# A change to a kernel

A Trainium2 kernel in Tile. Each change is traced through the code before it is run; then its result is given, and at the end why.

## The inputs

From the reference program:

~~~python
D_MODEL = 1024
BATCH = 1
SEQ = 1024
DEPTH = 1
MEM_LEN = 256
DIFF_HEADS = 8
DIFF_HEAD_DIM = 64
DIFF_WIDTH = DIFF_HEADS * 2 * DIFF_HEAD_DIM
Q_BLOCK = 128
RET_HEADS = 4
RET_KEY_DIM = 128
RET_VAL_DIM = 256
RET_QK_WIDTH = RET_HEADS * RET_KEY_DIM
RET_WIDTH = RET_HEADS * RET_VAL_DIM
RET_CHUNK = 128
LRU_WIDTH = D_MODEL
LRU_BLOCKS = 8
LRU_BLOCK_W = LRU_WIDTH // LRU_BLOCKS
CONV_WIDTH = 4
LRU_C = 8.0
N_BRANCH = 3
XA_HEADS = 4
XA_HEAD_DIM = 128
XA_WIDTH = XA_HEADS * XA_HEAD_DIM
D_FF = 4 * D_MODEL
IN_WIDTHS = (DIFF_WIDTH, DIFF_WIDTH, DIFF_WIDTH, RET_QK_WIDTH, RET_QK_WIDTH, RET_WIDTH, RET_WIDTH, LRU_WIDTH, LRU_WIDTH, N_BRANCH * D_MODEL)
IN_COLS = 3 * DIFF_WIDTH + 2 * RET_QK_WIDTH + 2 * RET_WIDTH + 2 * LRU_WIDTH + N_BRANCH * D_MODEL
kernel_name = 'hybrid_diffattn_retention_rglru_gated'
~~~

The reference program's inputs, by name, type and shape:

~~~text
x: float32 [1, 1024, 1024]
mem: float32 [1, 256, 1024]
norm_mix: float32 [1, 1024]
w_in: float32 [1, 1024, 11264]
diff_lq1: float32 [1, 64]
diff_lk1: float32 [1, 64]
diff_lq2: float32 [1, 64]
diff_lk2: float32 [1, 64]
diff_subln: float32 [1, 128]
lru_conv_w: float32 [1, 4, 1, 1024]
lru_conv_b: float32 [1, 1024]
lru_wa: float32 [1, 8, 128, 128]
lru_ba: float32 [1, 1024]
lru_wx: float32 [1, 8, 128, 128]
lru_bx: float32 [1, 1024]
lru_lambda: float32 [1, 1024]
w_branch: float32 [1, 3, 1024, 1024]
w_out: float32 [1, 1024, 1024]
norm_xattn: float32 [1, 1024]
norm_mem: float32 [1, 1024]
xa_wq: float32 [1, 1024, 512]
xa_wkv: float32 [1, 1024, 1024]
xa_wo: float32 [1, 512, 1024]
norm_mlp: float32 [1, 1024]
mlp_w1: float32 [1, 1024, 4096]
mlp_w2: float32 [1, 4096, 1024]
norm_final: float32 [1024]
~~~

## The kernel

This version passes the check below. Parts that the changes do not touch are left out, as marked.

~~~python
import itertools
from contextlib import ExitStack
import numpy as np
import concourse.bass as bass
import concourse.tile as tile
from concourse import mybir
F32 = mybir.dt.float32
F32R = mybir.dt.float32r
AF = mybir.ActivationFunctionType
ALU = mybir.AluOpType
AX = mybir.AxisListType
PSUM = bass.MemoryType.PSUM
DRAM = bass.MemoryType.DRAM
P = 128
S = 1024
D = 1024
KT = 8
HB = 512
# ... lines 19 to 31 left out
        self.hi, self.lo = hi, lo
    def __getitem__(self, key):
        return Split(self.hi[key], self.lo[key])
class Kernel:
    def __init__(self, tc, a, out, ctx):
        self.tc, self.nc, self.a, self.out, self.ctx = tc, tc.nc, a, out, ctx
        self.last, self.put_off = {}, []
        self.sp = self.sps = None
    def mm3(self, ps, lhs, rhs, start, stop, **kw):
        nc = self.nc
        nc.tensor.matmul(ps, lhsT=lhs.hi, rhs=rhs.hi, start=start, stop=False, **kw)
        nc.tensor.matmul(ps, lhsT=lhs.hi, rhs=rhs.lo, start=False, stop=False, **kw)
        nc.tensor.matmul(ps, lhsT=lhs.lo, rhs=rhs.hi, start=False, stop=stop, **kw)
    def mmk(self, ps, pairs, onto=False):
# ... lines 46 to 53 left out
    def after(self, key, ins):
# ... lines 55 to 59 left out
        self.last[key] = ins
    def weight(self, unit, kts, pool=None, tag="w", wbufs=2, dst=None, lo=None):
        st = self.stage.tile([P, D], F32, tag="st", name="st")
        self.after("wdma", self.nc.sync.dma_start(st, unit))
        w = dst
        if dst is None:
            w = (pool or self.wpool).tile([P, 2, D], F32R, tag=tag, name=tag, bufs=None if pool is None else wbufs)
        s = Split(w[:, 0, :], w[:, 1, :])
        self.after("wsplit", self.split(s, st, lo or self.nc.gpsimd))
        return Split(*[p.rearrange("p (k c) -> p k c", k=kts) for p in (s.hi, s.lo)])
# ... lines 70 to 72 left out
    def norm_rows(self, xt, gain, work, bufs=2):
        nc = self.nc
        xs = work.tile([P, D], F32, tag="xs", name="xs", bufs=bufs)
        ss = self.small.tile([P, 1], F32, tag="ss", name="ss", bufs=4)
        nc.scalar.activation(xs, xt, AF.Square, accum_out=ss)
        rs = self.small.tile([P, 1], F32, tag="rs", name="rs", bufs=4)
        self.rstd(rs, ss, 1.0 / D, 1e-6)
        self.norm_ins = nc.vector.scalar_tensor_tensor(xs, xt, rs, gain, op0=ALU.mult, op1=ALU.mult)
        return xs
    def rows_T(self, xs, dst, psum, key=None):
        for q in range(2):
            tp = psum.tile([P, 4, P], F32, tag="tp", name="tp", bufs=2)
            for k in range(4):
                kt = 4 * q + k
                self.nc.tensor.transpose(tp[:, k, :], xs[:, kt * P:(kt + 1) * P], self.ident)
# ... lines 88 to 90 left out
    def later(self, f=None, depth=1):
        if f is not None:
            self.put_off.append(f)
        while len(self.put_off) > (depth if f is not None else max(0, len(self.put_off) - 1)):
            self.put_off.pop(0)()
            if f is None:
                break
# ... lines 98 to 101 left out
    def setup(self):
# ... lines 103 to 106 left out
        self.wpool = ctx.enter_context(tc.tile_pool(name="wpool", bufs=4))
        self.dram = ctx.enter_context(tc.tile_pool(name="dram", bufs=1, space=DRAM))
        self.ps = ctx.enter_context(tc.tile_pool(name="ps", bufs=2, space=PSUM))
        dr = lambda n, shape: self.dram.tile(shape, F32, name=n)
        self.orT, self.odT, self.olT = dr("orT", [D, S]), dr("odT", [D, S]), dr("olT", [D, S])
        self.rows = dr("rows", [16, HB])
        self.onT, self.hTs = dr("onT", [D, S]), dr("hTs", [4, P, 4, HB])
        self.acc = [dr(f"acc{i}", [D, S]) for i in range(3)]
        self.oTs = [dr(f"oTs{i}", [4, P, 4, HB]) for i in range(3)]
        self.gsp = dr("gsp", [3 * D, S])
        self.h1 = self.dram.tile([8, 7, P, 2, HB], F32, name="h1")
        self.x2, self.x3 = dr("x2", [S, D]), dr("x3", [S, D])
# ... lines 119 to 129 left out
        for _ in range(3):
# ... lines 131 to 151 left out
    def softplus(self):
        nc, sm = self.nc, self.const
        lam8 = self.vec[:, V_LAM:V_LAM + 8]
        t = [sm.tile([P, 8], F32, name=f"sp{i}") for i in range(4)]
# ... lines 156 to 176 left out
    def norm_x(self, work):
        nc = self.nc
        self.hT = [[self.block(self.slotA) for _ in range(2)] for _ in range(2)]
        for st in range(8):
# ... lines 181 to 187 left out
            xs = self.norm_rows(xt, g, work)
            if st == 0:
                self.after("first", self.norm_ins)
                yield
            self.rows_T(xs, [b[:, :, c:c + P] for b in self.hT[st // 4]], self.rps, "wsplit" if st == 0 else None)
# ... lines 193 to 196 left out
    def ret_proj(self, h, n, c):
# ... lines 198 to 200 left out
        ps = self.ps.tile([P, HB], F32, tag="mm", name="psq")
# ... lines 202 to 213 left out
        nc.vector.scalar_tensor_tensor(c["v"].lo, ps[:, 256:512], w, f32(c["v"].hi), op0=ALU.mult, op1=ALU.subtract)
# ... lines 215 to 227 left out
    def ret_state(self, h, n, c):
        nc, rp = self.nc, self.rp
        sps = self.rps.tile([P, P], F32, tag="s", name="sps")
        self.mm3(sps, c["kT"], c["qT"], True, True)
        sm = rp.tile([P, P], F32, tag="sm", name="sm", bufs=2)
        nc.vector.tensor_tensor(sm, sps, self.tril, op=ALU.mult)
# ... lines 234 to 274 left out
    def ret_weights(self, h, pool, *lo, us=range(4)):
        lo = lo or [self.nc.gpsimd]
        w = [self.weight(self.a["w_ret"][h, u], 2, *((pool, "wr") if u < 2 else ()), lo=lo[u % len(lo)]) for u in us]
        self.wn = w if 0 in us else self.wn + w
    def retention(self, pool):
        nc = self.nc
        stages = [self.ret_proj, self.ret_trans, self.ret_state, self.ret_out, self.ret_store]
        cs = [(h, n, {}) for h in range(4) for n in range(8)]
        def step(t):
            for k, f in enumerate(stages):
                if 0 <= t - k < len(cs):
                    f(*cs[t - k])
        with pool("nx") as work:
            rows = self.norm_x(work)
            next(rows)
            lo = (nc.vector, nc.vector)
            self.ret_weights(0, self.rp, *lo, us=range(1))
            self.after("first", self.lo_ins)
            next(rows)
            self.ret_weights(0, self.rp, *lo, us=range(1, 3))
            next(rows)
            self.ret_weights(0, self.rp, *lo, us=range(3, 4))
            self.ret_consts()
            for t in range(6):
                next(rows)
                step(t)
        with pool("hs") as hp:
            for t in range(6, len(cs) + len(stages) - 1):
# ... lines 303 to 309 left out
    def h_sums(self, kt, half, hp):
# ... lines 311 to 314 left out
        T1, T2, T3, T4, x = (t[:, i, :] for i in range(5))
        part = lambda h, q: [f32(p) for p in (self.hT[h][q].hi[:, kt, c], self.hT[h][q].lo[:, kt, c])]
        B11, B21, B12, B22 = part(0, 0), part(0, 1), part(1, 0), part(1, 1)
        tt = lambda o, a, b, op=ALU.subtract: v.tensor_tensor(o, a, b, op=op)
        for o, a, b in ((T1, B12, B11), (T3, B22, B12)):
# ... lines 320 to 322 left out
        for o, a, b in ((T2, B22, T1), (T4, B21, T2)):
# ... lines 324 to 336 left out
    def diff_v(self, pr):
        wv = [self.weight(self.a["w_dv"][pr, u], 4) for u in range(2)]
        vs = [self.ap.tile([P, 2, 8, P], F32R, tag="v", name="vd", bufs=3) for _ in range(2)]
        vs = [Split(v[:, 0], v[:, 1]) for v in vs]
        self.vd[2 * pr], self.vd[2 * pr + 1] = vs
        for sp in range(4):
            ps = self.ps.tile([P, 2, 2, P], F32, tag="mm", name="psv")
            for j in range(2):
                self.mmk(ps[:, j].rearrange("p a b -> p (a b)"),
                         [(self.hs(2 * sp + j, kt), wv[kt // 4][:, kt % 4, :]) for kt in range(KT)])
            for e in range(2):
                self.split(vs[e][:, 2 * sp:2 * sp + 2, :], ps[:, :, e, :])
            yield
    def diff_qk(self, h):
# ... lines 351 to 355 left out
        for half in range(2):
# ... lines 357 to 360 left out
            for c, (x, y) in enumerate(((lower, upper), (upper, lower))):
# ... lines 362 to 365 left out
        for half in range(2):
# ... lines 367 to 370 left out
            for c, (x, y) in enumerate(((lower, upper), (upper, lower))):
# ... lines 372 to 375 left out
    def diff_scores(self, h, i):
# ... lines 377 to 380 left out
        scs = [aps.tile([P, 2 * HB], F32, tag="sc", name="sc", bufs=2) for _ in range(2)]
        cols = slice((i % 4) * P, (i % 4 + 1) * P)
        qt = q[i // 4]
        for b in range((n + HB - 1) // HB):
            e = min(HB, n - b * HB)
            for c, sc in enumerate(scs):
                nc.tensor.matmul(sc[:, b * HB:b * HB + e], lhsT=qt[:, c, cols], rhs=k[b][:, c, 0:e], start=True, stop=False)
            for c, sc in enumerate(scs):
                x = slice(64 * c, 64 * c + 64)
                nc.tensor.matmul(sc[:, b * HB:b * HB + e], lhsT=qt[x, 2, cols], rhs=k[b][x, c, 0:e], start=False, stop=True)
        for sc in scs:
# ... lines 392 to 394 left out
            p = ap.tile([P, S], F32, tag="p", name="p", bufs=5)
# ... lines 396 to 404 left out
    def diff_trans(self, h, j):
        aT = []
        for g in range(j + 1):
# ... lines 408 to 413 left out
            blocks = [(0, 2 * g), (1, 2 * g)] + ([(1, 2 * g + 1)] if g == j else [(0, 2 * g + 1), (1, 2 * g + 1)])
            for b, (qi, kb) in enumerate(blocks):
# ... lines 416 to 418 left out
            self.split(t[:, 0:len(blocks), :], tp[:, 0:len(blocks), :])
            aT.append(t)
        self.aTd = aT
    def diff_av(self, h, j):
# ... lines 423 to 433 left out
        for x, (s, l, r) in enumerate(ops):
            self.mm3(self.oTd[:, s], l, r, x == 0, x == len(ops) - 1)
    def diff_out(self, h, half):
# ... lines 437 to 445 left out
        nc.tensor.matmul(ms, lhsT=self.onesr, rhs=s2.lo, start=False, stop=True)
# ... lines 447 to 457 left out
        row = self.rows[2 * h + half:2 * h + half + 1, :]
# ... lines 459 to 471 left out
    def attention(self):
        self.vd, self.qkd, self.am = {}, {}, {}
        for _ in self.diff_v(0):
            pass
        rest = [self.diff_qk(0)]
        for _ in range(3):
            next(rest[0])
# ... lines 479 to 482 left out
        def out(h, half):
            outs.append(self.diff_out(h, half))
            next(outs[-1], 0)
        def advance():
            outs[:] = [f for f in outs if next(f, 0) != 0]
        for h in range(8):
# ... lines 489 to 496 left out
            fill = [f for f, n in fill for _ in range(n)]
# ... lines 498 to 504 left out
            for i in range(8):
                advance()
                self.diff_scores(h, i)
                if i in at:
                    next(fill.pop(0), 0)
# ... lines 510 to 513 left out
        for f in late:
            f()
            if f is late[-1]:
                for g in fill:
                    next(g, 0)
            next(self.hp)
        while outs:
            advance()
    def lru_weights(self, n, sp):
        st = sp.tile([P, 2, P], F32, tag="lws", name="lws")
        t = sp.tile([P, 2, 2, P], F32R, tag="lw", name="lw")
        s = Split(t[:, 0], t[:, 1])
        for i, k in enumerate(("w_la", "w_lx")):
# ... lines 527 to 529 left out
    def lru_conv(self, n, c, sp):
        nc, lx = self.nc, c["lx"]
        col = lambda base, t=0: self.vec[:, base + 8 * t + n:base + 8 * t + n + 1]
        xc = c["xc"] = sp.tile([P, S], F32, tag="xc", name="xc")
        nc.vector.tensor_scalar(xc, lx[:, 0:S], col(V_CW, 0), col(V_CB), op0=ALU.mult, op1=ALU.add)
        for t in range(1, 4):
            nc.vector.scalar_tensor_tensor(xc, lx[:, t:t + S], col(V_CW, t), xc, op0=ALU.mult, op1=ALU.add)
    def lru_split(self, c):
        xs = self.wpool.tile([P, 2, S], F32R, tag="w", name="xcs")
        c["xs"] = Split(xs[:, 0, :], xs[:, 1, :])
        self.after("wsplit", self.split(c["xs"], c["xc"]))
    def lru_gate(self, n, c, sp, last):
        nc = self.nc
        col = lambda base: self.vec[:, base + n:base + n + 1]
        if not last:
            c["lw"] = self.lru_weights(n, sp)
            c["r"], c["g"] = (sp.tile([P, S], F32, tag=t, name=t) for t in "rg")
        xc, gy, xs, r, g = (c[k] for k in ("xc", "gy", "xs", "r", "g"))
        dst, w, vb = (g, c["lw"][1], V_BX) if last else (r, c["lw"][0], V_BA)
        for half in range(2):
            sl = slice(half * HB, (half + 1) * HB)
            ps = self.ps.tile([P, HB], F32, tag="mm", name="psr")
            self.mm3(ps, w, xs[:, sl], True, True)
            nc.scalar.activation(dst[:, sl], ps, AF.Sigmoid, bias=col(vb))
        if not last:
# ... lines 555 to 562 left out
        nc.vector.tensor_tensor(gy, gy, g, op=ALU.mult)
        nc.sync.dma_start(self.olT[n * P:(n + 1) * P, :], gy)
    def l4(self, sp):
        return sp.tile([P, S], F32, tag="l4", name="l4", bufs=3)
    def h_products(self):
        nc, v, a = self.nc, self.nc.vector, self.a
        H = {"B11": self.hT[0][0], "B21": self.hT[0][1], "B22": self.hT[1][1]}
        self.sf = self.slotA.tile([P, 8, HB], F32, tag="s", name="sf")
        self.n_units = 0
        jobs = [("rg", n) for n in range(4)] + [("gate", n) for n in range(self.n_gates, 24, 2)]
        for n in range(8):
            jobs.insert(2 + 2 * n, ("lru", n))
# ... lines 575 to 591 stand in the diff
                def out(o, f=None):
                    if y is not None:
                        tt(o, x, y)
                    if y is None or f is not None:
                        nc.scalar.activation(o, x if y is None else o, f or AF.Copy)
                if kind == "lru":
                    if i == 1:
                        out(c["lx"][:, 3 + j * HB:3 + (j + 1) * HB])
                    else:
                        out(c["gy"][:, sl], AF.Gelu_apprx_tanh)
                    return
                o = self.l4(sp)
                row = slice((2 * n + i) * P, (2 * n + i + 1) * P)
                if kind == "gate":
                    g = self.gate_order[n + i]
                    out(o[:, 0:HB])
                    nc.sync.dma_start(self.gsp[g * P:(g + 1) * P, sl], o[:, 0:HB])
                else:
                    nc.sync.dma_start(o[:, HB:], self.onT[row, sl])
                    out(o[:, 0:HB], AF.Silu)
# ... lines 612 to 618 stand in the diff
                self.softplus()
            if p > 0 and jobs[p - 1][0] == "lru":
                if k == 7:
                    self.lru_split(cs[p - 1])
                elif k in (4, 3):
                    self.lru_gate(jobs[p - 1][1], cs[p - 1], sp, k == 3)
            if k == 4:
# ... lines 626 to 655 stand in the diff
        nc, src, dst = self.nc, self.o_in(i), self.oTs[i]
        t = [sp.tile([P, 2, HB], F32, tag=t, name=t) for t in "rg"]
        for e in range(2):
            r = (2 * q + e) * P
            self.after("hdma", nc.sync.dma_start(t[e], src[r:r + P, :].rearrange("p (j c) -> p j c", j=2)))
        (b11, b12), (b21, b22) = ([x[:, j, :] for j in range(2)] for x in t)
        for o, x, y in ((b11, b12, b11), (b12, b22, b12), (b22, b22, b11), (b21, b21, b22)):
            nc.vector.tensor_tensor(o, x, y, op=ALU.subtract)
        for e in range(2):
            nc.sync.dma_start(dst[2 * e:2 * e + 2, :, q, :].rearrange("i p c -> p i c"), t[e])
    def o_in(self, i):
        return (self.odT, self.orT, self.olT)[i]
    def load_blocks(self, i, tile):
# ... lines 669 to 675 stand in the diff
                right[name] = self.block(slot)
                self.fill_block(right[name], x, tile)
                yield
        return right, load()
    def fill_block(self, b, x, tile):
# ... lines 681 to 684 left out
    def gates(self, count, pool, tag):
        nc = self.nc
        for _ in range(count):
            i = self.gate_order[self.n_gates]
            self.n_gates += 1
            w = self.weight(self.a["w_gate"][i], 8)
# ... lines 691 to 697 left out
    def branch(self, order, i, right, bw, st, sps, nxt):
        nc, v = self.nc, self.nc.vector
        tile = lambda: st.tile([P, 2, HB], F32, tag="st2", name="st2")
        after, load = (None, None) if nxt is None else self.load_blocks(nxt, tile)
        mT = [[None, None], [None, None]]
        cs = [{} for _ in range(4)]
        def emit(n, j, x, y):
            rows, sl = slice(n * P, (n + 1) * P), slice(j * HB, (j + 1) * HB)
            sg = bw.tile([P, HB], F32, tag="sg", name="sgb", bufs=4)
            nc.sync.dma_start(sg, self.gsp[i * D + n * P:i * D + (n + 1) * P, sl])
            nc.scalar.activation(sg, sg, AF.Sigmoid)
            if order > 0:
                pv = bw.tile([P, HB], F32, tag="pv", name="pv", bufs=3)
                nc.sync.dma_start(pv, self.acc[order - 1][rows, sl])
            o = bw.tile([P, HB], F32, tag="y", name="y", bufs=3)
            if y is not None:
                z = x if (n % 2, j) == (0, 1) else o
                v.tensor_tensor(z, x, y, op=ALU.add)
                x = z
            v.tensor_tensor(o, x, sg, op=ALU.mult)
            if order > 0:
                nc.gpsimd.tensor_tensor(o, o, pv, op=ALU.add)
            if nxt is not None or n < 4:
# ... lines 721 to 740 stand in the diff
                mT[k - 1][1] = self.block(self.slotA)
            elif k in (6, 7):
                j = 7 - k
# ... lines 744 to 749 stand in the diff
        for jp in (0, 2):
            xts = []
            for cb in range(2):
                for e in range(2):
                    j = jp + e
                    rows, back = (slice((4 * n + j) * P, (4 * n + j + 1) * P) for n in (half, 1 - half))
# ... lines 756 to 765 left out
                    if cb == 1:
                        nc.sync.dma_start(self.x2[rows, :], xt)
                        xs = self.norm_rows(xt, self.gx, work)
                        self.later(lambda xs=xs, j=j: self.rows_T(xs, [b[:, :, j * P:(j + 1) * P] for b in hx], psum))
# ... lines 770 to 786 left out
    def mem_path(self, psum):
        nc, a, hm = self.nc, self.a, self.hm
        for m in range(2):
            self.rows_T(self.mxs[m], [hm[:, 4 * q:4 * q + 4, m * P:(m + 1) * P] for q in range(2)], psum)
# ... lines 791 to 802 left out
        ps = self.ps.tile([P, HB], F32, tag="mm", name="psxq")
# ... lines 804 to 807 left out
    def xa_scores(self, half, h, c, sp):
# ... lines 809 to 811 left out
        for j in range(2):
            s = (2 * sp + j) * P
# ... lines 814 to 817 left out
        if sp == 0:
            c["p"] = self.xw.tile([P, 4, MEM], F32, tag="ts", name="px", bufs=2)
        p = c["p"][:, 2 * sp:2 * sp + 2, :]
        l = self.small.tile([P, 2], F32, tag="lx", name="lxs")
# ... lines 822 to 826 left out
    def xa_trans(self, half, h, c, sp):
# ... lines 828 to 830 left out
        for m in range(2):
            for j in range(2):
                self.nc.tensor.transpose(tp[:, m, j, :], c["p"][:, 2 * sp + j, m * P:(m + 1) * P], self.ident)
        self.split(c["pT"][:, :, sp * 256:(sp + 1) * 256], tp.rearrange("p m j c -> p m (j c)"))
# ... lines 835 to 838 left out
    def xa_out(self, st, cb, g):
        nc, half, j = self.nc, st // 4, st % 4
        if cb == 0:
            self.xts[st] = self.xw.tile([P, D], F32, tag="xt", name="xt3", bufs=2)
            nc.sync.dma_start(self.xts[st], self.x2[st * P:(st + 1) * P, :])
        xt = self.xts[st]
        ps = self.ps.tile([P, HB], F32, tag="mm", name="psxo")
# ... lines 846 to 848 left out
        if cb == 1:
            nc.sync.dma_start(self.x3[st * P:(st + 1) * P, :], xt)
            xs = self.norm_rows(xt, g, self.xw)
            self.later(lambda: self.mlp_rows(xs, st), 9)
    def mlp_rows(self, xs, st):
        nc, v, hf = self.nc, self.nc.vector, self.hf
        col = slice(st // 2 * P, (st // 2 + 1) * P)
        b = {k: t[:, :, col] for k, t in hf.items()}
        tps = [self.tps() for _ in range(2)]
        for q, tp in enumerate(tps):
            for k in range(4):
                kt = 4 * q + k
                nc.tensor.transpose(tp[:, k, :], xs[:, kt * P:(kt + 1) * P], self.ident)
# ... lines 862 to 866 left out
        T = [self.xw.tile([P, 2, 4, P], F32, tag="ts", name="mt", bufs=2) for _ in range(2)]
        T = [T[i // 2][:, i % 2] for i in range(4)]
        sub = lambda o, x, y, eng=v: eng.tensor_tensor(o, x, y, op=ALU.subtract)
        self.split(b["B22"], t22)
        nc.scalar.copy(T[2], t12)
        sub(T[2], t22, T[2])
        sub(T[0], t12, f32(b["B11"].hi))
        sub(T[0], T[0], f32(b["B11"].lo))
        sub(T[1], t22, T[0])
        for i in (2, 0, 1):
            self.split(b[f"T{i + 1}"], T[i], nc.gpsimd)
    def mlp_t4(self, i, g):
        col = slice(i * P, (i + 1) * P)
        b = {k: t[:, :, col] for k, t in self.hf.items()}
        t = self.xw.tile([P, 2, 4, P], F32, tag="ts", name="mt4", bufs=2)
        for x, p in ((0, "hi"), (1, "lo")):
            g.tensor_tensor(t[:, x], f32(getattr(b["B21"], p)), f32(getattr(b["T2"], p)), op=ALU.subtract)
        g.tensor_tensor(t[:, 0], t[:, 0], t[:, 1], op=ALU.add)
        self.split(b["T4"], t[:, 0], g)
    def xattn(self, hx, work, psum):
        self.hx, self.xw, self.xps = hx, work, psum
        q, pT = (self.slotB.tile([P, 4, D], F32R, tag="s", name="xtmp") for _ in range(2))
        self.xt_q = q.rearrange("p u (t c) -> p u t c", t=2)
        self.xt_p = pT.rearrange("p (u t) (m c) -> p u t m c", u=2, m=2)
        cs = [(half, h, {}) for half in range(2) for h in range(4)]
        Q, AV = (lambda u, f=f: f(*cs[u]) for f in (self.xa_q, self.xa_av))
        def SC(u):
            for sp in range(2):
                if u < 8:
                    self.xa_scores(*cs[u], sp)
                if u > 0:
                    self.xa_trans(*cs[u - 1], sp)
        Q(0)
        self.later()
        Q(1)
        Q(2)
        self.mem_path(psum)
# ... lines 904 to 914 left out
        A, B = self.slotA, self.slotB
        slots = {"B11": A, "B21": A, "B22": A, "T1": B, "T2": B, "T3": A}
        self.hf = {k: self.block(s) for k, s in slots.items()}
        self.tps = lambda: psum.tile([P, 4, P], F32, tag="tp", name="tpm")
        self.xts = {}
        for i in range(4):
            for cb in range(2):
                self.xa_out(i, cb, g)
            if i == 1:
                self.later()
# ... lines 925 to 927 left out
            if i > 1:
                self.later()
        return g
    def xa_last(self, g):
        self.tps = lambda: self.mps.tile([P, 4, P], F32, tag="p", name="tpm", bufs=6)
        self.sraw = self.slotB.tile([P, 8, HB], F32, tag="s", name="sraw")
        self.hf["T4"] = self.block(self.slotB)
        for st in (4, 6, 5, 7):
            for cb in range(2):
                self.xa_out(st, cb, g)
# ... lines 938 to 944 stand in the diff
        tt(s1, raw["A21"], raw["A22"], ALU.add)
        tt(raw["A21"], raw["A11"], raw["A21"], ALU.subtract)
        tt(s2, s1, raw["A11"], ALU.subtract)
        tt(s4, raw["A12"], s2, ALU.subtract)
        raw.update(S1=s1, S2=s2, S4=s4, S3=raw["A21"])
    def raw_pair(self, units, second=None):
        raw = {}
        for i, unit in enumerate(units):
            st = second if i and second is not None else self.stage.tile([P, D], F32, tag="st", name="st")
            self.after("wdma", self.nc.sync.dma_start(st, unit))
            for j in range(2):
                raw[f"A{i + 1}{j + 1}"] = st[:, j * HB:(j + 1) * HB]
        return raw
    def left_part(self, k, c, eng):
        w, tt = c["w"], lambda o, x, y, op: eng.tensor_tensor(o, x, y, op=op)
        if k == 1:
            tt(c["s1"], w["A21"], w["A22"], ALU.add)
            w["S1"], w["S2"], w["S3"] = c["s1"], w["A11"], w["A21"]
            tt(w["S3"], w["A11"], w["A21"], ALU.subtract)
            tt(w["S2"], c["s1"], w["A11"], ALU.subtract)
# ... lines 965 to 977 stand in the diff
        t = self.utile[:, self.n_units % 2]
        self.n_units += 1
        u = Split(t[:, 0], t[:, 1])
# ... lines 981 to 991 stand in the diff
        ps = c[b]
        self.mmk(ps, [(u[:, kt, :], r[:, kt, :]) for kt in range(4)], onto)
        t0, t1 = c["t"]
        if k == 1:
            nc.scalar.copy(t0, ps)
            if apart:
                del c[b]
        elif k == 2:
            emit(0, 0, ps, None if onto else t0)
        elif k == 6:
            v.tensor_tensor(ps, ps, t0, op=ALU.add)
# ... lines 1003 to 1019 stand in the diff
        def ready(name, *needs):
            ok = name not in c and all(n in c for n in needs)
            if ok:
                c[name] = True
            return ok
        t0, t1 = c["t"]
        if ready("u1", 1):
            nc.scalar.copy(t0, c[1])
        if ready("c11", 2, "u1"):
            emit(0, 0, c[2], t0)
        if ready("u2", 6, "c11"):
            v.tensor_tensor(t0, c[6], t0, op=ALU.add)
        if ready("u3", 7, "u2"):
            v.tensor_tensor(t1, c[7], t0, op=ALU.add)
        if ready("c22", 5, "u3"):
            emit(1, 1, c[5], t1)
            v.tensor_tensor(t0, c[5], t0, op=ALU.add)
        if ready("c21", 4, "u3"):
# ... lines 1038 to 1052 stand in the diff
                c["h"][i] = self.xw.tile([P, 2, HB], F32, tag=("xt", "ts")[i], name="hab", bufs=2)
            o = c["h"][i][:, j]
            if y is None:
                nc.scalar.activation(o, x, AF.Relu)
                nc.scalar.activation(o, o, AF.Square)
            else:
# ... lines 1059 to 1066 stand in the diff
            tt(t[:, 0], a[:, 1], a[:, 0], ALU.subtract)
            tt(a[:, 1], b[:, 1], a[:, 1], ALU.subtract)
            tt(t[:, 1], b[:, 1], t[:, 0], ALU.subtract)
            tt(t4, b[:, 0], t[:, 1], ALU.subtract)
            dst = self.h1[p // 2][:, :, p % 2, :]
            for i, x in enumerate((a, b, t)):
                nc.sync.dma_start(dst[2 * i:2 * i + 2].rearrange("u p c -> p u c"), x)
            nc.sync.dma_start(dst[6], t4)
    def w2_raw(self, c):
        t = self.slotA.tile([P, 4, D], F32, tag="s", name="w2")
        self.after("wdma", self.nc.sync.dma_start(t, self.a["w_2"][4 * c:4 * c + 4].rearrange("f p d -> p f d")))
        raw = {f"A{i + 1}{j + 1}": t[:, j::2, i * HB:(i + 1) * HB] for i in range(2) for j in range(2)}
        self.left(raw, *(self.xw.tile([P, 2, HB], F32, tag=t, name="s2", bufs=2) for t in ("xt", "xt", "ts")), self.nc.gpsimd)
        return raw
    def w2_unit(self, src, lo):
        t = self.wpool.tile([P, 2, 2, HB], F32R, tag="w", name="wu")
        u = Split(t[:, 0], t[:, 1])
        self.after("wsplit", self.split(u, src, lo))
        return u
    def h1_unit(self, c, name):
# ... lines 1087 to 1090 left out
        st = self.stage.tile([P, 2, HB], F32, tag="st", name="sth")
        self.after("wdma", self.nc.sync.dma_start(st, self.h1[c, self.H1.index(name)]))
# ... lines 1093 to 1095 left out
    def mlp2(self, c, acc, mps, gf):
        nc, v, g = self.nc, self.nc.vector, self.nc.gpsimd
        first, last = c == 0, c == 7
        def add(k, x, st, eng=v):
            eng.tensor_tensor(acc[k][:, st, :], acc[k][:, st, :], x if isinstance(x, bass.AP) else acc[x][:, st, :], op=ALU.add)
        raw = self.w2_raw(c)
        if last:
            for st in range(4):
                add(3, 5, st, g)
        for k in (1, 2, 4, 5, 7, 6, 3) if first else (1, 6, 7, 2, 4, 5, 3):
            w, h = self.w2_unit(raw[self.LEFT[k]], v if last and k in (7, 4, 5, 3) else g), self.h1_unit(c, self.RIGHT[k])
            if first and k in (2, 4, 5):
# ... lines 1108 to 1112 left out
            for st in range(4):
                ps = mps.tile([P, HB], F32, tag="m2", name="ps2")
                self.mmk(ps, [(h[:, r, st * P:(st + 1) * P], w[:, r, :]) for r in range(2)])
                if first and k in (1, 6, 7):
# ... lines 1117 to 1119 left out
                if not last:
# ... lines 1121 to 1124 left out
                elif k == 6:
                    add(7, 6, st)
                    add(3, 6, st, g)
                elif k == 7:
                    add(4, 7, st)
                    add(5, 7, st, g)
                elif k == 5:
                    add(3, ps, st)
                self.out_rows(st, k, acc[k][:, st, :], gf)
    def out_rows(self, st, k, x, gf):
        nc = self.nc
        if k in (2, 5):
            o = (k == 5) * HB
            xs = self.xw.tile([P, D], F32, tag=("ts", "xs")[st % 2], name="xsf", bufs=2)
            ss = self.small.tile([P, 2], F32, tag="ssf", name="ssf", bufs=8)
            nc.scalar.activation(xs[:, o:o + HB], x, AF.Square, accum_out=ss[:, 0:1])
            nc.gpsimd.tensor_tensor(xs[:, o:o + HB], x, gf[:, o:o + HB], op=ALU.mult)
            self.rows[k, st] = (xs, ss, o)
        elif k in (4, 3):
            xs, ss, o = self.rows[{4: 2, 3: 5}[k], st]
            row = (2 * st + (k == 3) + 4) % 8 * P
            n = HB - o
            nc.scalar.activation(xs[:, n:n + HB], x, AF.Square, accum_out=ss[:, 1:2])
            rs = self.small.tile([P, 1], F32, tag="rs", name="rsf", bufs=4)
            nc.gpsimd.tensor_tensor(rs, ss[:, 0:1], ss[:, 1:2], op=ALU.add)
            self.rstd(rs, rs, 1.0 / D, 1e-6)
            nc.scalar.activation(xs[:, o:o + HB], xs[:, o:o + HB], AF.Copy, scale=rs)
            nc.sync.dma_start(self.out[row:row + P, o:o + HB], xs[:, o:o + HB])
            nc.vector.scalar_tensor_tensor(xs[:, n:n + HB], x, rs, gf[:, n:n + HB], op0=ALU.mult, op1=ALU.mult)
# ... lines 1154 to 1169 stand in the diff
        for ks in ((1, 2), (4, 5), (7, 6), (3,)):
            t = self.slotB.tile([P, 2, 4, HB], F32, tag="s", name="acc")
            for i, k in enumerate(ks):
                acc[k] = t[:, i]
        gf = self.gain(self.xw, 4)
        for c in range(8):
            self.mlp2(c, acc, mps, gf)
    def run(self):
        tc, nc, a = self.tc, self.nc, self.a
        pool = lambda name, bufs=1, side="right", **kw: tc.tile_pool(name=name, bufs=bufs, side=side, reuse_waits="tile", **kw)
        self.setup()
        with pool("slotA", bufs=4, side="left") as self.slotA:
            self.n_gates, self.gate_order = 0, [b * 8 + n for b in (1, 0, 2) for n in range(8)]
            with pool("ret") as self.rp, pool("rps", space=PSUM) as self.rps:
                self.retention(pool)
            with pool("att") as self.ap, pool("aps", space=PSUM) as self.aps:
                self.attention()
            with pool("slotB", bufs=4) as self.slotB:
                with pool("sps", space=PSUM) as sps:
                    with pool("sp") as self.sp:
                        self.sps = sps
                        for _ in self.hp:
                            pass
                    with pool("bst", bufs=2) as st, pool("bw") as bw:
                        right = self.branch(0, 1, self.right, bw, st, sps, 0)
                        right = self.branch(1, 0, right, bw, st, sps, 2)
                        mT = self.branch(2, 2, right, bw, st, sps, None)
                A, B = self.slotA, self.slotB
                with pool("work") as work:
                    with pool("xps", bufs=2, space=PSUM) as xps:
                        wx = [B.tile([P, 2, 2, D], F32R, tag="s", name="wx") for _ in range(2)]
                        w = [[self.weight(a["w_o"][0, u], 2, dst=wx[u // 2][:, u % 2]) for u in range(4)]]
                        w.append([self.weight(a["w_o"][1, u], 2) for u in range(4)])
                        hx = [[self.block(A) for _ in range(2)]]
                        self.w_out(0, mT, w, hx[0], work, xps)
                        hx.append([self.block(s) for s in (A, B)])
                        self.w_out(1, mT, w, hx[1], work, xps)
                        self.mem_slot()
                        self.mem_norm(work)
                        g = self.xattn(hx, work, xps)
                    with pool("mps", space=PSUM) as self.mps:
                        self.xa_last(g)
                        self.mlp_in()
                    with pool("m2ps", bufs=6, space=PSUM) as m2ps:
                        self.mlp_out(m2ps)
def host_arrays(x, mem, norm_mix, w_in, diff_lq1, diff_lk1, diff_lq2, diff_lk2, diff_subln, lru_conv_w, lru_conv_b,
# ... lines 1216 to 1218 left out
    def units(w, kts):
# ... lines 1220 to 1231 left out
    dq, dk, dv, rq, rk, rv, rg, lx, ly, gt = (w[:, o[i]:o[i + 1]] for i in range(10))
    eo = lambda t: t.reshape(D, 4, 64, 2).transpose(0, 1, 3, 2).reshape(D, 4, P)
    ret = np.concatenate([eo(rq), eo(rk), rv.reshape(D, 4, 256)], axis=2).reshape(D, 4 * 512)
    col = lambda v: v.reshape(-1, P).T
    vec = np.concatenate([col(diff_subln[0]), col(lru_conv_w[0]), col(lru_conv_b[0]), col(lru_ba[0]), col(lru_bx[0]),
                          col(lru_lambda[0])], axis=1)
    pos = np.arange(S, dtype=np.float32)
    angle = (np.float32(1.0) / np.power(np.float32(10000.0), np.linspace(0.0, 1.0, 64, dtype=np.float32))).astype(np.float32)
    phase = (pos[:, None] * angle[None, :]).astype(np.float32)
    cs, sn = np.cos(phase), np.sin(phase)
    tiles = lambda t: c(t.reshape(8, P, -1).transpose(1, 0, 2).astype(np.float32))
    cosr = tiles(np.concatenate([cs, cs], axis=1))
    sinr = tiles(np.concatenate([-sn, sn], axis=1))
    lg = np.log1p(-np.exp2(-5.0 - np.arange(4, dtype=np.float64)))
    p1 = np.arange(1, S + 1, dtype=np.float64)[:, None] * lg[None, :]
# ... lines 1247 to 1251 left out
    return {
# ... lines 1253 to 1255 left out
        "w_ret": cols(ret, 512, 2), "w_rg": cols(rg, P, 8)[:, 0],
        "w_dqk": c(np.stack([cols(dq, P, 8)[:, 0], cols(dk, P, 8)[:, 0]], axis=1)), "w_dv": cols(dv, 256, 4),
        "w_lru": c(np.stack([cols(lx, P, 8)[:, 0], cols(ly, P, 8)[:, 0]], axis=1)),
        "w_gate": cols(gt, P, 8)[:, 0],
        "w_br": c(np.concatenate([cols(halves(w_branch[0, b]), P, 8)[:, 0] for b in range(3)])),
        "w_la": c(lru_wa[0].transpose(1, 0, 2)), "w_lx": c(lru_wx[0].transpose(1, 0, 2)),
        "w_o": cols(w_out[0], 512, 2), "w_xq": cols(xa_wq[0], P, 8)[:, 0],
        "w_xk": cols(xa_wkv[0][:, :512], P, 8)[:, 0], "w_xv": units(xa_wkv[0][:, 512:], 2),
        "w_xo": cols(xa_wo[0], 512, 2), "w_1": cols(mlp_w1[0], P, 8)[:, 0], "w_2": units(mlp_w2[0], 1),
        "cos": cosr, "sin": sinr, "rdec": rdec, "cmat": cmat,
    }
def kernel(**inputs):
    import concourse.bacc as bacc
    from concourse.bass_utils import run_bass_kernel_spmd
    arrays = {"in_" + k: v for k, v in host_arrays(**{k: np.asarray(v) for k, v in inputs.items()}).items()}
    nc = bacc.Bacc("TRN2", target_bir_lowering=False, num_devices=1)
    a = {k[3:]: nc.dram_tensor(k, v.shape, mybir.dt.from_np(v.dtype), kind="ExternalInput").ap() for k, v in arrays.items()}
    out = nc.dram_tensor("out", (S, D), F32, kind="ExternalOutput").ap()
    with tile.TileContext(nc) as tc, ExitStack() as ctx:
        Kernel(tc, a, out, ctx).run()
    r = run_bass_kernel_spmd(nc, [arrays], core_ids=[0])
    return r.results[0]["out"].reshape(1, S, D)
~~~

## The check

Each version is built for the chip and then run in the instruction-level simulator with its race detector on. The run must end, and the outputs must be finite and agree with the reference within bounds. A version can fail by a data race, a semaphore race, a deadlock, NaN or inf, wrong values, a read of memory that it has not written, or a refusal by the build. The simulator fills memory that was never written with NaN and refuses most reads of bytes that still belong to an earlier tile. Tile gives a tile its slot at its first write; tiles of one tag take their slots in the order in which the code first writes them, while other ready work may be reordered; a deadlock over slots is found when the kernel is built.

## Change 1, to the kernel above

~~~diff
--- before.py
+++ after.py
@@ -575,17 +575,22 @@
         cs, m = [{} for _ in jobs], len(jobs)
         sums = {4: [(0, 0)], 6: [(1, 0), (1, 1)], 8: [(1, 2), (1, 3)], 10: [(0, 1), (0, 2)], 12: [(0, 3)],
                 14: [(2, 0), (2, 1)], 18: [(2, 2)], 20: [(2, 3)]}
+        UNITS = {"lru": lambda n, i: a["w_lru"][n, 1 - i], "rg": lambda n, i: a["w_rg"][2 * n + i],
+                 "gate": lambda n, i: a["w_gate"][self.gate_order[n + i]]}
+        def load(p):
+            if p < m and "w" not in cs[p]:
+                kind, n = jobs[p]
+                self.pair_load(p, cs[p], [UNITS[kind](n, i) for i in range(2)])
+        def prep(p, k):
+            load(p)
+            self.prepare(k, cs[p], nc.gpsimd if k in (4, 3) else v)
+            if k == 6:
+                load(p + 1)
         def run(p, k):
             (kind, n), c, sp, sps = jobs[p], cs[p], self.sp, self.sps
-            if kind == "lru":
-                units = [a["w_lru"][n, 1], a["w_lru"][n, 0]]
-                if k == 1:
-                    c["lx"], c["gy"] = sp.tile([P, S + 3], F32, tag="lx", name="lx"), self.l4(sp)
-                    nc.gpsimd.memset(c["lx"][:, 0:3], 0.0)
-            elif kind == "rg":
-                units = [a["w_rg"][2 * n + i] for i in range(2)]
-            else:
-                units = [a["w_gate"][self.gate_order[n + i]] for i in range(2)]
+            if kind == "lru" and k == 1:
+                c["lx"], c["gy"] = sp.tile([P, S + 3], F32, tag="lx", name="lx"), self.l4(sp)
+                nc.gpsimd.memset(c["lx"][:, 0:3], 0.0)
             def emit(i, j, x, y):
                 tt = lambda o, x, y, op=ALU.add: v.tensor_tensor(o, x, y, op=op)
                 sl = slice(j * HB, (j + 1) * HB)
@@ -612,7 +617,7 @@
                     tt(o[:, 0:HB], o[:, 0:HB], o[:, HB:], ALU.mult)
                     nc.sync.dma_start(self.orT[row, sl], o[:, 0:HB])
             psum = (lambda: self.ps.tile([P, HB], F32, tag="mm", name="ps1")) if k == 1 and p < 2 else None
-            self.pair(p, k, c, units, H, psum or self.p6(sps), emit, nc.gpsimd if k in (4, 3) else v, psum is not None)
+            self.product(k, c, H, psum or self.p6(sps), emit, psum is not None)
             if kind == "lru" and k == 4:
                 self.lru_conv(n, c, sp)
             if p == 1 and k == 7:
@@ -626,30 +631,34 @@
                 for i, q in sums.get(p, ()):
                     self.o_sums(i, q, sp)
         for p in range(2):
+            prep(p, 1)
             run(p, 1)
             yield
         tags = itertools.cycle(("l4", "r", "l4", "g", "l4", "xc"))
-        for i in (2, 3, 1, 4):
+        for i in (2, 1, 3, 4):
             b = H[f"T{i}"] = self.block(self.slotB)
             for q in range(2):
                 tag = next(tags)
                 st = self.sp.tile([P, 2, HB], F32, tag=tag, name="stt", bufs=3 if tag == "l4" else None)
                 self.after("hdma", nc.sync.dma_start(st, self.hTs[i - 1][:, 2 * q:2 * q + 2, :]))
                 self.split(b[:, 2 * q:2 * q + 2, :], st, nc.gpsimd if q and i != 2 else v)
-        for k in (2, 6, 7, 5, 4, 3):
-            for p in range(2):
-                run(p, k)
-        self.staggered(range(2, m - 2), run)
+        self.play([(p, k) for k in (2, 6, 5, 7, 4, 3) for p in range(2)] + self.overlapped(range(2, m - 2)), prep, run)
         tags = itertools.cycle("rg")
-        self.right, load = self.load_blocks(1, lambda: self.sp.tile([P, 2, HB], F32, tag=next(tags), name="sto"))
-        for k in self.BY_BLOCK:
-            for p in range(m - 2, m):
-                run(p, k)
-            next(load)
-    def staggered(self, pairs, run):
-        slots = sorted((7 * i + 2 * j, p, k) for i, p in enumerate(pairs) for j, k in enumerate(self.ORDER))
-        for _, p, k in slots:
+        self.right, blocks = self.load_blocks(1, lambda: self.sp.tile([P, 2, HB], F32, tag=next(tags), name="sto"))
+        def last(p, k):
             run(p, k)
+            if p == m - 1:
+                next(blocks)
+        self.play([(p, k) for k in self.ORDER for p in range(m - 2, m)], prep, last)
+    SLOT = {1: 0, 6: 3, 2: 4, 5: 5, 7: 6, 4: 8, 3: 9}
+    def overlapped(self, pairs):
+        return [x[1:] for x in sorted((7 * p + s, p, k) for p in pairs for k, s in self.SLOT.items())]
+    def play(self, seq, prep, run, ahead=3):
+        for i in range(-ahead, len(seq)):
+            if i + ahead < len(seq):
+                prep(*seq[i + ahead])
+            if i >= 0:
+                run(*seq[i])
     def p6(self, psum):
         return lambda: psum.tile([P, HB], F32, tag="p", name="ps1", bufs=6)
     def o_sums(self, i, q, sp):
@@ -669,7 +678,7 @@
         rows = self.o_in(i).rearrange("(k e p) c -> e p k c", e=2, p=P)
         T, A, B = self.oTs[i], self.slotA, self.slotB
         src = [("B11", rows[0][:, :, 0:HB], A), ("T2", T[3], B), ("B21", rows[1][:, :, 0:HB], A),
-               ("T3", T[1], B), ("T1", T[0], B), ("T4", T[2], B), ("B22", rows[1][:, :, HB:], A)]
+               ("T1", T[0], B), ("T3", T[1], B), ("T4", T[2], B), ("B22", rows[1][:, :, HB:], A)]
         right = {}
         def load():
             for name, x, slot in src:
@@ -721,20 +730,18 @@
                 nc.sync.dma_start(self.acc[order][rows, sl], o)
             else:
                 self.split(mT[j][1][:, n % 4, :], o)
+        def pairs_load(p):
+            if p < 4 and "w" not in cs[p]:
+                self.pair_load(p, cs[p], [self.a["w_br"][i * 8 + 2 * p + e] for e in range(2)])
+        def prep(p, k):
+            pairs_load(p)
+            self.prepare(k, cs[p], nc.gpsimd if k in (4, 3) else v)
+            if k == 6 and p < 2:
+                pairs_load(p + 1)
         def run(p, k):
-            units = [self.a["w_br"][i * 8 + 2 * p + e] for e in range(2)]
-            self.pair(p, k, cs[p], units, right, self.p6(sps), lambda e, j, x, y: emit(2 * p + e, j, x, y),
-                      nc.gpsimd if k in (4, 3) else v)
-        first = sorted((7 * p + 2 * j, p, k) for p in range(2) for j, k in enumerate(self.ORDER))
-        early = {(1, 5): (2, 1), (1, 3): (3, 1)}
-        for _, p, k in first:
-            run(p, k)
-            if (p, k) in early:
-                run(*early[p, k])
-        for k in self.BY_BLOCK:
-            for p in (2, 3):
-                if k > 1:
-                    run(p, k)
+            self.product(k, cs[p], right, self.p6(sps), lambda e, j, x, y: emit(2 * p + e, j, x, y))
+            if p < 3:
+                return
             if nxt is not None:
                 next(load)
             elif k in (1, 2):
@@ -744,6 +751,9 @@
                 mT[j][0] = self.block(self.slotB)
                 x = self.acc[2][:, j * HB:(j + 1) * HB].rearrange("(k p) c -> p k c", p=P)
                 self.fill_block(mT[j][0], x, tile)
+        seq = self.overlapped(range(2))
+        seq.insert(seq.index((1, 4)), (2, 1))
+        self.play(seq + [(p, k) for k in self.ORDER for p in (2, 3) if (p, k) != (2, 1)], prep, run)
         return mT if nxt is None else after
     def w_out(self, half, mT, w, hx, work, psum):
         nc, a = self.nc, self.a
@@ -938,7 +948,7 @@
             self.later()
     LEFT = {1: "A11", 2: "A12", 3: "S4", 4: "A22", 5: "S1", 6: "S2", 7: "S3"}
     RIGHT = {1: "B11", 2: "B21", 3: "B22", 4: "T4", 5: "T1", 6: "T2", 7: "T3"}
-    ORDER = BY_BLOCK = (1, 6, 2, 7, 5, 4, 3)
+    ORDER = (1, 6, 2, 5, 7, 4, 3)
     H1 = ("B11", "T3", "B21", "B22", "T1", "T2", "T4")
     def left(self, raw, s1, s2, s4, eng):
         tt = lambda o, x, y, op: eng.tensor_tensor(o, x, y, op=op)
@@ -965,13 +975,14 @@
         elif k == 2:
             w["S4"] = w["A12"]
             tt(w["S4"], w["A12"], w["S2"], ALU.subtract)
-    def pair(self, p, k, c, units, right, psum, emit, lo, apart=False):
-        if k == 1:
-            st = self.sf[:, 6:8, :].rearrange("p k c -> p (k c)") if p % 2 else None
-            c["w"] = self.raw_pair(units, st)
-            c["s1"] = self.sf[:, 4 + p % 2, :]
-            c["t"] = self.sf[:, 2 * p % 4, :], self.sf[:, 2 * p % 4 + 1, :]
-        self.product(k, c, right, psum, lo, emit, apart)
+    def pair_load(self, p, c, units):
+        st = self.sf[:, 6:8, :].rearrange("p k c -> p (k c)") if p % 2 else None
+        c["w"] = self.raw_pair(units, st)
+        c["s1"] = self.sf[:, 4 + p % 2, :]
+        c["t"] = self.sf[:, 2 * p % 4, :], self.sf[:, 2 * p % 4 + 1, :]
+    def prepare(self, k, c, lo):
+        c["u", k] = self.pair_unit(c["w"][self.LEFT[k]], lo)
+        self.left_part(k, c, self.nc.vector)
     def pair_unit(self, src, lo):
         if self.n_units % 2 == 0:
             self.utile = self.wpool.tile([P, 2, 2, HB], F32R, tag="w", name="wu")
@@ -981,11 +992,9 @@
         self.after("wsplit", self.split(u, src, lo))
         return Split(*[x.rearrange("p (k c) -> p k c", k=4) for x in (u.hi, u.lo)])
     BANK = {1: "X", 2: "X", 6: "Y", 7: "Y", 4: "Y", 5: "Z", 3: "Z"}
-    def product(self, k, c, right, psum, lo, emit, apart=False):
+    def product(self, k, c, right, psum, emit, apart=False):
         nc, v = self.nc, self.nc.vector
-        u = self.pair_unit(c["w"][self.LEFT[k]], lo)
-        self.left_part(k, c, v)
-        r, b = right[self.RIGHT[k]], self.BANK[k]
+        u, r, b = c["u", k], right[self.RIGHT[k]], self.BANK[k]
         onto = b in c
         if not onto:
             c[b] = psum()
@@ -1003,17 +1012,14 @@
             nc.scalar.copy(t0, ps)
         elif k == 7:
             nc.scalar.copy(t1, ps)
-        elif k == 5:
-            emit(1, 1, ps, t1)
+            emit(1, 1, c["Z"], t1)
         elif k == 4:
             emit(1, 0, ps, None)
-        else:
+        elif k == 3:
             emit(0, 1, ps, t0)
-    def product_apart(self, k, c, right, psum, lo, emit):
+    def product_apart(self, k, c, right, psum, emit):
         nc, v = self.nc, self.nc.vector
-        u = self.pair_unit(c["w"][self.LEFT[k]], lo)
-        self.left_part(k, c, v)
-        r = right[self.RIGHT[k]]
+        u, r = c["u", k], right[self.RIGHT[k]]
         ps = psum()
         self.mmk(ps, [(u[:, kt, :], r[:, kt, :]) for kt in range(4)])
         c[k] = ps
@@ -1038,15 +1044,15 @@
             emit(1, 0, c[4], t1)
         if ready("c12", 3, "c22"):
             emit(0, 1, c[3], t0)
+    def mlp1_load(self, p, c):
+        if "w" in c:
+            return
+        st = self.sraw[:, 4 + 2 * (p % 2):6 + 2 * (p % 2), :].rearrange("p k c -> p (k c)")
+        c["w"] = self.raw_pair([self.a["w_1"][2 * p + i] for i in range(2)], st)
+        c["s1"] = self.sraw[:, p % 2, :]
+        c["h"], c["n"] = [None, None], 0
     def mlp1(self, p, k, c):
         nc, v = self.nc, self.nc.vector
-        if k == 1:
-            st = self.sraw[:, 4 + 2 * (p % 2):6 + 2 * (p % 2), :].rearrange("p k c -> p (k c)")
-            c["w"] = self.raw_pair([self.a["w_1"][2 * p + i] for i in range(2)], st)
-            c["s1"] = self.sraw[:, p % 2, :]
-            t = self.xw.tile([P, 2, HB], F32, tag="xs", name="ut", bufs=2)
-            c["t"] = t[:, 0], t[:, 1]
-            c["h"], c["n"] = [None, None], 0
         tt = lambda o, x, y, op=ALU.add: v.tensor_tensor(o, x, y, op=op)
         def emit(i, j, x, y):
             if c["h"][i] is None:
@@ -1059,8 +1065,11 @@
                 tt(o, x, y)
                 v.scalar_tensor_tensor(o, o, 0.0, o, op0=ALU.max, op1=ALU.mult)
             c["n"] += 1
+        if k == 1:
+            t = self.xw.tile([P, 2, HB], F32, tag="xs", name="ut", bufs=2)
+            c["t"] = t[:, 0], t[:, 1]
         f = self.product_apart if p < 2 else self.product
-        f(k, c, self.hf, self.p6(self.mps), nc.gpsimd if p > 1 and k in (4, 3) else v, emit)
+        f(k, c, self.hf, self.p6(self.mps), emit)
         if c["n"] == 4:
             a, b = c["h"]
             t, t4 = self.xw.tile([P, 2, HB], F32, tag="ts", name="ht", bufs=2), self.sraw[:, 2 + p % 2, :]
@@ -1154,16 +1163,23 @@
             nc.sync.dma_start(self.out[row:row + P, n:n + HB], xs[:, n:n + HB])
     def mlp_in(self):
         self.n_units = 0
-        cs = [{}, {}]
-        for p, k in [(p, k) for k in (1, 2, 3, 7, 6) for p in range(2)] + [(0, 5), (0, 4), (1, 5), (1, 4)]:
+        cs = [{} for _ in range(16)]
+        v, g = self.nc.vector, self.nc.gpsimd
+        def prep(p, k):
+            self.mlp1_load(p, cs[p])
+            self.prepare(k, cs[p], g if p > 1 and k in (4, 3) else v)
+            if (k == 6 and 1 < p < 15) or (p, k) == (1, 4):
+                self.mlp1_load(p + 1, cs[p + 1])
+        def run(p, k):
             self.mlp1(p, k, cs[p])
-            if k == 1 and p == 1:
-                self.later()
-            if k == 7:
-                for i in (p, p + 2):
-                    self.mlp_t4(i, self.nc.vector if i != 1 else self.nc.gpsimd)
-        cs += [{} for _ in range(14)]
-        self.staggered(range(2, 16), lambda p, k: self.mlp1(p, k, cs[p]))
+            if p < 2:
+                if k == 1 and p == 1:
+                    self.later()
+                if k == 7:
+                    for i in (p, p + 2):
+                        self.mlp_t4(i, v if i != 1 else g)
+        first = [(p, k) for k in (1, 2, 3, 7, 6) for p in range(2)] + [(0, 5), (0, 4), (1, 5), (1, 4)]
+        self.play(first + self.overlapped(range(2, 16)), prep, run)
     def mlp_out(self, mps):
         nc = self.nc
         self.n_units, self.rows, acc = 0, {}, {}
~~~

### Trace

1. Hunks in diff order.
   - h_products: `UNITS`, `load`, `prep` are new; `run` drops its unit lists and keeps the `lx`/`gy` tiles. Touches stage tag "st", `sf`, wpool tag "w".
   - `self.pair` becomes `self.product`.
   - The T blocks load as 2,1,3,4 (slotB). Products go through `play`, three preparations ahead. `staggered` gives way to `SLOT`/`overlapped`.
   - load_blocks swaps T1 and T3.
   - branch: `pairs_load`, `prep`, `run`, `seq`.
   - `ORDER` becomes 1,6,2,5,7,4,3.
   - `pair` splits into `pair_load` and `prepare`; product loses its split. C22 is now emitted at k=7 from bank "Z".
   - mlp1: load moved into `mlp1_load`; "xs" tile `t` stays at k=1. mlp_in uses `play`.

2. Left operands. `left_part` overwrites inputs: at k=1 A21 becomes S3 and A11 becomes S2; at k=2 A12 becomes S4. Does any new order read an overwritten value? `prepare` calls `pair_unit` before `left_part`, so A11 and A12 are split first. In 1,6,2,5,7,4,3, unit 6 reads S2 after 1, unit 2 reads A12, 5 reads S1, 7 S3, 4 A22, and 3 reads S4 after 2. The first pairs use 1 then 2,6,5,7,4,3, and mlp_in's first uses 1,2,3,7,6,5,4. S2 survives k=2, since only A12 is written. All names exist at first use.

3. Product algebra with 5 before 7. k=1: X=M1, t0=M1. k=6: Y=M6, then `v.tensor_tensor(ps, ps, t0, op=ALU.add)` gives U2 in Y and t0=U2. k=2: X=M1+M2, emitted with y None. k=5: Z=M5, nothing else. k=7: Y=U2+M7=U3, t1=U3, `emit(1, 1, c["Z"], t1)` gives M5+U3. k=4: Y=U3+M4. k=3: Z=M5+M3, emitted with t0=U2. These are the four Winograd blocks. For p<2 in h_products X was deleted, so k=2 uses t0=M1; there 2 runs before 6 overwrites t0.

4. Accumulating onto Y after a VectorE write needs the bits set. The Trainium skill's PSUM page says engine writes leave `has_written` alone; k=6's matmuls set it. The intervening k=5 starts in Z, a different bank, and `first_mm` clears only its own bank. In `emit`, branch writes back into x only for `(n % 2, j) == (0, 1)`, which is k=3, the last use of Z. The C22 emit reads one PSUM and one SBUF operand, legal on VectorE.

5. PSUM slots, six of tag "p". The steady order is 1(p), 4(p-1), 3(p-1), 6(p), 2(p), 5(p), 7(p). At 1(p): Y,Z of p-1 and X of p, three banks. The tail with two interleaved pairs holds X,X,Y,Y, frees X at k=2, then takes Z,Z: at most four. No excess.

6. wpool, four slots, two units per tile. When unit i+3 is prepared, units i..i+3 are pending, spanning at most three tiles. lru_split adds `xcs` at run (p,7), after that product was emitted; it stays until run (p,3), three products on. At prep i+4, units i+1..i+4 take at most three tiles, plus xcs makes four. Does a later tile need xcs's slot too soon? The fourth unit tile after it begins at unit i+10 or later; the xcs reader is at run i+3, emitted before prep i+7. It fits.

7. Raw weights and the stage. In steady state `if k == 6: load(p + 1)` comes after preps 4 and 3 of p-1, so only pair p is live; an even pair takes two stage tiles, an odd one a stage tile and `sf[:, 6:8]`. Three tiles serve, as they had to before, when neighbouring pairs also overlapped. `sf[:, 6:8]` and s1 of parity p-1 have had all their reads emitted; Tile orders the overwrite.

8. The first segment differs. The sequence is (0,2),(1,2),(0,6),(1,6),..., so prep(1,6) loads pair 2 while pairs 0 and 1 still hold three stage tiles; five would be wanted. The stage's count is in a left-out line. Could this deadlock? If slots lack, pair 2's DMAs are not ready until the splits of (0,4) and (0,3) release pair 0's tiles. What does that release need? Splits of pairs 0 and 1, wpool slots freed by their products, and emits with `nc.sync.dma_start(o[:, HB:], self.onT[row, sl])`. None reads pair 2's data. The emits' DMAs come later in code on the same sync queue, but the slot-blocked load is merely unready and other ready work may pass it. The next "wdma" load is prep(2,6), later still. No cycle appears.

9. lru path. lx is filled by C22 (k=7) and C21 (k=4); `lru_conv` follows k=4's product. lru_split at (p+1,7) comes after (p,4). Gates run at (p+1,4) and (p+1,3), after (p,3) finished gy. r and g: lru jobs are at even p, hence gates at odd p, while `sums` keys are all even; no overlap in the single slots. olT for key 18 needs rows n=4,5: jobs 10 and 12, stored at 11 and 13. Fine.

10. Block loads. `next(blocks)` runs seven times after k=1,6,2,5,7,4,3 of the last pair: B11,T2,B21,T1,T3,T4,B22. RIGHT names the same blocks, so each old block has had its last reader. The swap in `src` and the T order 2,1,3,4 agree.

11. branch sequence: (0,1),(0,6),(0,2),(0,5),(0,7),(1,1),(0,4),(0,3),(1,6),(1,2),(1,5),(1,7),(2,1),(1,4),(1,3),(3,1),(2,6),(3,6).... prep(1,6) loads pair 2 after pair 0's last split. Pair 3 loads at prep(3,1), after prep(1,3). In the last branch mT[0][1] is created after run(3,1), before run(2,2) emits into j=0; mT[1][1] after run(3,2), before run(2,7) emits j=1. acc[2] rows n<4 are written by pairs 0 and 1, complete by (1,3), before fill at (3,6).

12. mlp_in. Every pair takes one stage tile and sraw 4:6 or 6:8. Pair 2 loads at prep (1,4), the final early preparation; pair p+1 at prep(p,6) for 2..14 reaches 15. The order of runs for p<2 is unchanged, so `self.later()` and mlp_t4 still precede their readers. `t` has two "xs" slots: t(p+2) at 7(p+2) follows (p,3) at 7p+9. h[1] on "ts" now starts at k=7 (slot 6), ends by 9, before the next at 13.

13. Leftovers: no printed call to `staggered`, `BY_BLOCK` or `pair` remains. `load` in h_products is not clobbered, because the generator is now `blocks`.

14. Weighing: no fault found. The riskiest access is pair 2's early load in step 8; what closes it is that splits of pairs 0 and 1 depend on nothing from `load(2)`. The forecast is that the version would pass, with residual risk of a slot deadlock there.

Verdict before the run: it passes the check (chance of passing: 77 in 100).

### Result

The version passed the check. It also gave the right result on a Trainium2 chip.

## Why change 1 passed

A near version read memory that it had not written, or went out of bounds:

~~~text
RuntimeError: Attempt to read data for sbuf tensor ut_16297 (id: 2050) accessed memory that's potentially conflicting with
  - ut_15973 (line 1070, 
~~~

From that version to this one:

~~~diff
--- before.py
+++ after.py
@@ -636,5 +636,5 @@
             yield
         tags = itertools.cycle(("l4", "r", "l4", "g", "l4", "xc"))
-        for i in (2, 3, 1, 4):
+        for i in (2, 1, 3, 4):
             b = H[f"T{i}"] = self.block(self.slotB)
             for q in range(2):
@@ -643,5 +643,5 @@
                 self.after("hdma", nc.sync.dma_start(st, self.hTs[i - 1][:, 2 * q:2 * q + 2, :]))
                 self.split(b[:, 2 * q:2 * q + 2, :], st, nc.gpsimd if q and i != 2 else v)
-        self.play([(p, k) for k in (2, 6, 7, 5, 4, 3) for p in range(2)] + self.overlapped(range(2, m - 2)), prep, run)
+        self.play([(p, k) for k in (2, 6, 5, 7, 4, 3) for p in range(2)] + self.overlapped(range(2, m - 2)), prep, run)
         tags = itertools.cycle("rg")
         self.right, blocks = self.load_blocks(1, lambda: self.sp.tile([P, 2, HB], F32, tag=next(tags), name="sto"))
@@ -1013,9 +1013,8 @@
         elif k == 7:
             nc.scalar.copy(t1, ps)
-        elif k == 5:
-            emit(1, 1, ps, t1)
+            emit(1, 1, c["Z"], t1)
         elif k == 4:
             emit(1, 0, ps, None)
-        else:
+        elif k == 3:
             emit(0, 1, ps, t0)
     def product_apart(self, k, c, right, psum, emit):
@@ -1170,5 +1169,5 @@
             self.mlp1_load(p, cs[p])
             self.prepare(k, cs[p], g if p > 1 and k in (4, 3) else v)
-            if k == 6 and p < 15:
+            if (k == 6 and 1 < p < 15) or (p, k) == (1, 4):
                 self.mlp1_load(p + 1, cs[p + 1])
         def run(p, k):
~~~

The easiest break is C22. `SLOT = {1: 0, 6: 3, 2: 4, 5: 5, 7: 6, 4: 8, 3: 9}` runs product 5 before 7, while t1 is first written at k=7 by `nc.scalar.copy(t1, ps)`. In the passing version that copy is followed by `emit(1, 1, c["Z"], t1)`, M5 waiting in its bank; `elif k == 3` keeps product 5 out of the last branch.

The near version had the same slots but kept `emit(1, 1, ps, t1)` under `elif k == 5`, so it read t1 one product early. In the MLP each pair makes a new "ut" tile with `bufs=2`. From pair 2 on, t1's half was unwritten while the slot still held an earlier tile's bytes. The message names two "ut" tiles; likely pair 2 reading over pair 0's. The deciding rule is the check's: the simulator refuses most reads of bytes that still belong to an earlier tile. In the earlier phases t1 is a slice of the one tile `sf`, so the same early read would be stale there, and nothing printed flags it.

The last hunk closes another fault, whose effect alone is not run. With `if k == 6 and p < 15`, prep (1,6) loads pair 2 into `sraw[:, 4:6]` before prep (0,4) splits pair 0's A22 from there. `(p, k) == (1, 4)` delays it past that split.

The trace in hindsight. The forecast was right. Step 3 decided it: it follows t1 from its copy at k=7 into the C22 emit and M5 waiting in Z. Step 12 places pair 2's load at prep (1,4), after pair 0's splits, though it does not say what an earlier load would overwrite. 

The open doubt was step 8. The recount agrees: three stage tiles held, five wanted at prep (1,6). The stage's count and part of `after` stand in left-out lines, so its no-deadlock argument, and step 7's "Three tiles serve", rested partly on them. The build passing settles that no slot deadlock exists. The trace ranked this load as riskiest; the near run points to t1 instead.

To carry over. When products are reordered, check for each temporary that its first write in the new order still precedes every read, above all where each pair gets a fresh tile; and check that an earlier load does not overwrite an operand still to be split.
